# A change to a kernel

A Trainium2 kernel in raw Bass. Each change is traced through the code before it is run; then its result is given, and at the end why.

## The inputs

From the reference program:

~~~python
D_MODEL = 1024
BATCH = 1
SEQ = 512
DEPTH = 2
DEC_BATCH = 8
DEC_SEQ = 1
PAST_LEN = 256
PAGE_SIZE = 128
D_PLE = 256
N_AB_LAYERS = (DEPTH + 1) // 2
N_C_LAYERS = DEPTH // 2
H_A = 8
HD_A = 64
D_A = H_A * HD_A
D_B = D_MODEL - D_A
CONV_B = 3
D_RNN = D_MODEL
N_BLK_C = 8
BS_C = D_RNN // N_BLK_C
CONV_C = 4
LRU_C = 8.0
D_FF = 2816
Q_BLOCK = 128
N_NORMS = 7
EPS = 1e-6
NEG = -1e30
D_IN_AB = 3 * D_A + H_A + 3 * D_B
AB_SPLITS = (D_A, 2 * D_A, 3 * D_A, 3 * D_A + H_A, 3 * D_A + H_A + D_B, 3 * D_A + H_A + 2 * D_B)
kernel_name = 'fox_conv_rglru_hybrid_step'
~~~

The reference program's inputs, by name, type and shape:

~~~text
x_prompt: float32 [1, 512, 1024]
x_sample: float32 [8, 1, 1024]
p_prompt: float32 [2, 1, 512, 256]
p_sample: float32 [2, 8, 1, 256]
cache_k: float32 [20, 1, 128, 8, 64]
cache_v: float32 [20, 1, 128, 8, 64]
cache_logf: float32 [20, 1, 128, 8]
state_conv_b: float32 [8, 1, 2, 512]
state_conv_c: float32 [8, 1, 3, 1024]
state_h_c: float32 [8, 1, 1024]
page_table: int32 [8, 2]
norms: float32 [2, 7, 1024]
ffn1_wi: float32 [2, 1024, 5632]
ffn1_wo: float32 [2, 2816, 1024]
ffn2_wi: float32 [2, 1024, 5632]
ffn2_wo: float32 [2, 2816, 1024]
ple_w_pe: float32 [2, 256, 1024]
ple_w_pg: float32 [2, 1024, 1024]
ab_w_in: float32 [1, 1024, 3080]
ab_b_f: float32 [1, 8]
ab_conv_w: float32 [1, 3, 512]
ab_w_out: float32 [1, 1024, 1024]
c_w_in: float32 [1, 1024, 2048]
c_conv_w: float32 [1, 4, 1024]
c_conv_b: float32 [1, 1024]
c_w_rg: float32 [1, 8, 128, 128]
c_b_rg: float32 [1, 1024]
c_w_ig: float32 [1, 8, 128, 128]
c_b_ig: float32 [1, 1024]
c_lam: float32 [1, 1024]
c_w_out: float32 [1, 1024, 1024]
~~~

## The kernel

This version passes the check below. Parts that the changes do not touch are left out, as marked.

~~~python
import math
from contextlib import ExitStack
import numpy as np
import concourse.bass as bass
from concourse import mybir
F32 = mybir.dt.float32
F32R = mybir.dt.float32r
I32 = mybir.dt.int32
ALU = mybir.AluOpType
ACT = mybir.ActivationFunctionType
AXX = mybir.AxisListType.X
P = 128
D = 1024
KC = D // P
SEQ, DEC = 512, 8
TOK = SEQ + DEC
HALF = TOK // 2
# ... lines 18 to 24 stand in the diff
CB, CC = 3, 4
# ... lines 26 to 28 left out
PAST = PAGES * PAGE
BH = DEC * HEADS
NN = 7
EPS = 1e-6
NEG = -1e30
# ... lines 34 to 40 stand in the diff
_at = 0
for _name, _n in (("norm", DEPTH * NN * KC), ("bf", 1), ("convb_w", CB * AC), ("convc_w", CC * KC),
# ... lines 43 to 54 left out
C_TILES = [("xr", 4), ("gates", 0), ("xr", 5), ("gates", 1), ("xr", 6), ("gates", 2), ("xr", 7), ("gates", 3),
           ("gt", 2), ("gates", 4), ("gt", 3), ("gates", 5), ("gt", 4), ("gates", 6), ("gt", 5), ("gates", 7),
# ... lines 57 to 74 stand in the diff
            js = [self.job[name] for name in names]
            for j, a in zip(js, [self.acc[j] for j in js[1:] + js[:1]]):
                self.acc[j] = a
        self.turn = [self.acc[:j].count(a) for j, a in enumerate(self.acc)]
# ... lines 79 to 85 stand in the diff
    pl = Plan()
    def first_group(s, units):
# ... lines 88 to 94 left out
        pl.add_job(f"{s}.first1.1", units[1])
        pl.add_job(f"{s}.first2.1", units[2])
# ... lines 97 to 104 stand in the diff
        pl.add_job(f"{s}.out0")
        pl.add_job(f"{s}.out1", f"{s}.out0")
        for pair in LAST_PAIRS:
            pl.add_job(f"{s}.{pair}.0")
        pl.add_job(f"{s + 1}.post0")
        for pair in LAST_PAIRS:
# ... lines 111 to 131 stand in the diff
            pl.add_unit(f"{s}.pe{m}", ("ple_w_pe", layer, 0, PLE_K, [col(m, 4)]))
# ... lines 133 to 139 left out
        pl.add_job(f"{s}.gate6")
# ... lines 141 to 147 stand in the diff
        gate0, c0, x0 = (f0 + HEADS + n * D_A for n in range(3))
# ... lines 149 to 204 left out
        for unit, job in (("xr6", "xr4"), ("gt2", "xr6"), ("gt4", "gt2"), ("gt6", "gt4"), ("out2", "gt6"),
                          ("out4", "gt7")):
            pl.early[pl.unit[f"{s}.{unit}"]] = f"{s}.{job}"
    for layer in range(DEPTH):
# ... lines 209 to 213 left out
PLAN = make_plan()
S_AB, S_C = 1, 5
# ... lines 216 to 220 left out
HALVED = PLAN.unit[f"{S_C}.out6"]
def trunk(nc, weights, params_d, const_d, x_d, p_d, kpages_d, vpages_d, lfpages_d, table_d,
# ... lines 223 to 230 stand in the diff
        def sb(name, shape, dt=F32):
            return ctx.enter_context(nc.sbuf_tensor(name, shape, dt))
        def sem(name):
            return ctx.enter_context(nc.semaphore(name))
        def overlay(*groups):
            made, most = [], 0
            for group in groups:
                with ExitStack() as own:
                    made += [own.enter_context(nc.sbuf_tensor(n, s, dt)) for n, s, dt in group]
                    most = max(most, sum(4 * math.prod(s[1:]) for _, s, _ in group))
            sb("under_" + groups[0][0][0], [P, (most + 63) // 4])
            return made
# ... lines 243 to 251 stand in the diff
        mean_of = sb("mean_of", [P, P])
# ... lines 253 to 255 left out
        rs_pre = sb("rs_pre", [P, TOK])
        rs_post = sb("rs_post", [P, TOK])
        xsum = sb("xsum", [P, TOK])
        ysum = sb("ysum", [P, TOK])
# ... lines 260 to 266 stand in the diff
        y, ring, v_tok, xi = overlay(
# ... lines 268 to 280 stand in the diff
             ("conv", [P, AC, TOK], F32), ("sc", [P, QB, SEQ], F32), ("pt", [P, QB, SEQ], F32),
# ... lines 282 to 299 left out
        def par(name, i=0, n=1, parts=P):
            at = PARAMS[name][0] + i
            return params[0:parts, at:at + n]
# ... lines 303 to 306 left out
        def pre_gain(s, c):
            return gain(s, (0, 2, 4, 6)[s % 4], c)
# ... lines 309 to 314 left out
        def cols(ap, half):
            return ap[:, half * HALF:(half + 1) * HALF]
        def two(ap):
            return ap.rearrange("p (a n) -> p a n", a=2)
        def half_of(ap, half):
            return ap[:, :, half * HALF:(half + 1) * HALF]
# ... lines 321 to 324 left out
        def acc_of(name):
            return acc[PLAN.acc[J[name]]]
# ... lines 327 to 336 left out
        def tile_of(j):
# ... lines 338 to 348 stand in the diff
        hi_ready, lo_ready = sem("hi_ready"), sem("lo_ready")
        acc_ready = sem("acc_ready")
        drained = [sem(f"drained{i}") for i in range(ACCS)]
        consts_made = sem("consts_made")
        half_made, nl_act, nl_made = sem("half_made"), sem("nl_act"), sem("nl_made")
# ... lines 354 to 359 left out
        silu_ready, h_ready = sem("silu_ready"), sem("h_ready")
        hidh_ready, hidl_ready = sem("hidh_ready"), sem("hidl_ready")
# ... lines 362 to 378 left out
        swapped_loaded = [sem(f"swapped_loaded{c}") for c in range(AC)]
# ... lines 380 to 386 stand in the diff
            j = J[name_or_j] if isinstance(name_or_j, str) else name_or_j
            eng.wait_ge(acc_ready, j + 1)
        def wait_drained(eng, name):
            eng.wait_ge(drained[PLAN.acc[J[name]]], PLAN.turn[J[name]] + 1)
        def drains(ins, name):
            ins.then_inc(drained[PLAN.acc[J[name]]], 1)
# ... lines 393 to 406 left out
        def wait_first(eng, s, i):
            for half in range(2):
                wait_drained(eng, f"{s}.first{i // 2}.{half}")
        @block.sync
        def _(sp):
# ... lines 412 to 418 stand in the diff
                    if i == 0 and n == 0:
                        sp.dma_start(params[:, gains], params_d[:, gains]).then_inc(in_gains, 16)
                    c = 2 * i + n
# ... lines 422 to 432 stand in the diff
            sp.wait_ge(y_stored, 16 * KC)
        @block.gpsimd
        def _(pool):
# ... lines 436 to 545 left out
        def _(act):
            order = [0]
            def chained(ins):
                order[0] += 1
                ins.then_inc(act_order, 1)
# ... lines 551 to 565 stand in the diff
                nc.scalar.activation(w_hi[n][:, part], raw(n)[:, part], ACT.Copy)\
                    .then_inc(quarter_hi if i < 3 else hi_ready, 1)
# ... lines 568 to 653 left out
            def hidden(s, j):
                g, up = gu_of(s, j)[:, 0, :], gu_of(s, j)[:, 1, :]
                if s == 0 and j == 0:
                    done(f"{s}.u0")
                if s % 4 and j < 3:
                    wait_first(act, s, 2 * j)
                else:
                    wait_drained(act, f"{s}.g{j}")
# ... lines 662 to 669 stand in the diff
                    wait_job(act, f"{POSTS[POSTS.index(s + 1) - 1]}.post1")
                nc.scalar.activation(ysq[1] if m else ysum[:, :], y[:, m, :], ACT.Square).then_inc(ysq_ready, 1)
            def square_pair(s, pair):
                n = LAST_PAIRS.index(pair[:5]) + 3 * int(pair[-1])
                wait_drained(act, f"{s}.{pair}")
# ... lines 675 to 681 left out
            def out_squares(s):
# ... lines 683 to 689 left out
                done(f"{s}.out23.0")
# ... lines 691 to 702 stand in the diff
                chained(nc.scalar.activation(xsq[0][0:HEADS, :], t[0][0:HEADS, :], ACT.Abs))
                nc.scalar.activation(xsq[1][0:HEADS, :], xsq[0][0:HEADS, :], ACT.Exp, scale=-1.0).then_inc(f_exp, 1)
                act.wait_ge(in_params, 16)
# ... lines 706 to 884 left out
        def _(dve):
            order = [0]
            def chained(ins):
                order[0] += 1
                ins.then_inc(dve_order, 1)
                dve.wait_ge(dve_order, order[0])
# ... lines 891 to 906 stand in the diff
# ... lines 907 to 1115 left out
            def scaled(out, name):
                wait_job(dve, name)
                drains(nc.vector.tensor_tensor(two(out), tile_of(J[name]), two(rs_pre[:, :]), ALU.mult), name)
            def hidden(s, j):
# ... lines 1120 to 1126 stand in the diff
                else:
                    if s == 0 and j == 0:
                        done(f"{s}.u0")
                    scaled(g, f"{s}.g{j}")
# ... lines 1131 to 1136 stand in the diff
                dve.wait_ge(h_ready, tile)
# ... lines 1138 to 1143 stand in the diff
                out = half_of(y[:, at:at + 2, :], half)
                wait_job(dve, name)
                drains(nc.vector.tensor_tensor(out, tile_of(J[name]), out, ALU.add) if IS_FFN(s) else
# ... lines 1147 to 1171 left out
            def old_taps():
                state = par("state_c", 0, KC * (CC - 1) * DEC).rearrange("p (c j b) -> p c j b", c=KC, j=CC - 1)
                w = lambda j: par("convc_w", j * KC, KC).unsqueeze(2).broadcast_to([P, KC, DEC])
                product = t[0][:, 0:KC * DEC].rearrange("p (c b) -> p c b", c=KC)
                chained(nc.vector.tensor_tensor(state[:, :, 0, :], state[:, :, 0, :], w(0), ALU.mult))
                for j in range(1, CC - 1):
# ... lines 1178 to 1199 stand in the diff
                    name = f"{s}.dec_s{i}"
# ... lines 1201 to 1203 left out
                    if i == STEPS - 1:
                        chained(ins)
                        ins = nc.vector.tensor_tensor(dtmp[:, :], acc_of(name)[0:BH, 1, 0:DEC], same_b, ALU.mult)
# ... lines 1207 to 1253 left out
                def softmax(h):
                    for qb in range(QB):
# ... lines 1256 to 1263 left out
                        ins = nc.vector.scalar_tensor_tensor(
# ... lines 1265 to 1509 left out
        def _(pe):
            def claim(j):
                if PLAN.turn[j]:
                    pe.wait_ge(drained[PLAN.acc[j]], PLAN.turn[j])
                return acc[PLAN.acc[j]]
            def chunk(a, slot, at, hi, lo, first, last, width=P):
                for n, (w, m) in enumerate(((w_hi, hi), (w_hi, lo), (w_lo, hi))):
                    for half in range(2):
                        ins = nc.tensor.matmul(a[0:width, half, 0:HALF], w[slot][:, at:at + width],
                                               m[:, half * HALF:(half + 1) * HALF],
                                               start=first and n == 0, stop=last and n == 2)
                return ins
# ... lines 1522 to 1524 left out
            def tile(name, n, ks, at, inp, wait=None, width=P, after=None):
                j = J[name]
                a = claim(j)
# ... lines 1528 to 1534 stand in the diff
            def wait_unit(n):
                pe.wait_ge(lo_ready, n + 1)
            def pair(s, names, unit, ks=KC, tiles=2, inp=None):
                n = U[f"{s}.{unit}"]
                wait_unit(n)
                for i, name in enumerate(names):
                    tile(f"{s}.{name}", n, ks, lambda c: (c * tiles + i) * P, inp or act_in)
            def k_outer(jobs, units, inp, wait_hi, wait_lo, chunks=range(KC), before_last=lambda: None):
                accs = [claim(j) for j in jobs]
                def product(n, c, w, part, start, stop):
# ... lines 1545 to 1551 stand in the diff
                    unit = units[n // 2]
# ... lines 1553 to 1587 left out
            def half_pair(name, unit, half, inp, wait_hi=None, wait_lo=None, before=None):
# ... lines 1589 to 1593 left out
                for c in range(KC):
# ... lines 1595 to 1599 left out
                    hi, lo = cols(hi, half), cols(lo, half)
                    for k, (w, part, wait) in enumerate(((w_hi, hi, wait_hi), (w_lo, hi, None), (w_hi, lo, wait_lo))):
                        if wait is not None:
# ... lines 1603 to 1609 stand in the diff
                n = U[f"{s}.out2"]
# ... lines 1611 to 1629 left out
            def begin_whole(s):
# ... lines 1631 to 1643 left out
                if s:
# ... lines 1645 to 1669 stand in the diff
                accs = [claim(J[f"{s}.out0"]), claim(J[f"{s}.out1"])]
                wait_unit(n)
                def halves(i, w, part, start, stop):
# ... lines 1673 to 1686 stand in the diff
                for kind, i in order:
                    hi, lo = inp(chunks[i])
# ... lines 1689 to 1858 left out
            def recurrent(s):
                begin(s, "xr0")
                for kind, c in C_TILES:
                    n = U[f"{s}.{'ri' if kind == 'gates' else kind}{c // 2 * 2}"]
                    wait_unit(n)
                    if kind == "gates":
# ... lines 1865 to 1871 stand in the diff
# ... lines 1872 to 1890 left out
def kernel(**inputs):
# ... lines 1892 to 1902 left out
    stream = np.empty(PLAN.size, f32)
    for _, at, size, (array, layer, k0, ks, ranges) in PLAN.units:
# ... lines 1905 to 1907 left out
    blocks = {
        "norm": by_chunk(a["norms"]),
        "bf": np.concatenate([a["ab_b_f"][0], np.zeros(P - HEADS, f32)]),
        "convb_w": by_chunk(a["ab_conv_w"][0]), "convc_w": by_chunk(a["c_conv_w"][0]),
        "convc_b": by_chunk(a["c_conv_b"][0]), "b_rg": by_chunk(a["c_b_rg"][0]),
        "b_ig": by_chunk(a["c_b_ig"][0]), "lam": by_chunk(a["c_lam"][0]),
# ... lines 1914 to 1938 left out
    for name, value in host.items():
        value = np.ascontiguousarray(value)
        arrays[f"in_{name}"] = value
        args.append(nc.dram_tensor(f"in_{name}", value.shape, mybir.dt.from_np(value.dtype), kind="ExternalInput").ap())
# ... lines 1943 to 1962 left out
~~~

## The check

Each version is built for the chip and then run in the instruction-level simulator with its race detector on. The run must end, and the outputs must be finite and agree with the reference within bounds. A version can fail by a data race, a semaphore race, a deadlock, NaN or inf, wrong values, a read of memory that it has not written, or a refusal by the build. The simulator fills memory that was never written with NaN and refuses most reads of bytes that still belong to an earlier tile.

## Change 1, to the kernel above

~~~diff
--- before.py
+++ after.py
@@ -18,7 +18,8 @@
 DEPTH = 2
 D_FF = 2816
 FT = D_FF // P
-HID = (14, FT - 14)
+PHASES = ((0, 7), (7, 14), (14, FT))
+ROWS = max(b - a for a, b in PHASES)
 HEADS, HD = 8, 64
 AC = HEADS * HD // P
 D_A = HEADS * HD
@@ -34,7 +35,11 @@
 QB = SEQ // P
 ACCS = 4
 UNIT = 2048
-SLOTS = 3
+ARENA = 3 * UNIT
+QUAD = 2 * P
+SUMS = 7 * QUAD
+LOADS = 5
+FORMS = 6
 RING = 4
 STEPS = DEC * PAGES // RING
 PARAMS = {}
@@ -57,18 +62,32 @@
            ("gt", 6), ("gt", 7)]
 LAST_PAIRS = ("out23", "out45", "out67")
 SUBS = 4 * DEPTH
+FIRST_SUM = lambda s: 6 if s % 4 else 5
 class Plan:
     def __init__(self):
         self.job, self.units, self.unit, self.last_of, self.early, self.size = {}, [], {}, {}, {}, 0
+        self.loads, self.top, self.last_of_sums = [], 0, {}
     def add_job(self, name, unit=None):
         self.job[name] = len(self.job)
         if unit is not None:
             self.last_of[unit] = name
     def add_unit(self, name, what):
-        size = what[3] * sum(b - a for a, b in what[4])
-        self.unit[name] = len(self.units)
-        self.units.append((name, self.size, size, what))
-        self.size += P * size
+        self.place(name, [what], UNIT)
+    def place(self, name, pieces, span):
+        start = -(-self.top // UNIT) * UNIT if span == UNIT else self.top
+        if start + span > ARENA:
+            start = 0
+        self.top = start + span
+        sizes = [what[3] * sum(b - a for a, b in what[4]) for what in pieces]
+        self.unit[name] = len(self.loads)
+        self.loads.append((name, self.size, sum(sizes), start, span, len(pieces)))
+        for what, size in zip(pieces, sizes):
+            self.units.append((name, self.size, size, what))
+            self.size += P * size
+    def blockers(self, n):
+        at, span = self.loads[n][3:5]
+        return [m for m in range(max(0, n - 8), n)
+                if self.loads[m][3] < at + span and at < self.loads[m][3] + self.loads[m][4]]
     def share_accs(self, turned):
         self.acc = [j % ACCS for j in range(len(self.job))]
         for names in turned:
@@ -79,7 +98,7 @@
     def refills(self):
         split_at = {self.unit[u] + 2: job for u, job in self.last_of.items()}
         split_at.update(self.early)
-        return {split_at[n]: n for n in range(2, len(self.units))}
+        return {split_at[n]: n for n in range(2, len(self.loads)) if n in split_at}
 def col(i, n=1):
     return (i * P, (i + n) * P)
 def make_plan():
@@ -97,8 +116,9 @@
         pl.early[pl.unit[units[2]]] = f"{s}.first0.0"
     def out_tiles(s, what, ks):
         for m in range(KC):
-            pl.add_unit(f"{s}.part{m}", (*what, 0, ks, [col(m)]))
-            pl.add_job(f"{s}.part{m}", f"{s}.part{m}")
+            if m % 2 == 0:
+                pl.add_unit(f"{s}.part{ks[0]}.{m}", (*what, ks[0], ks[1] - ks[0], [col(m, 2)]))
+            pl.add_job(f"{s}.part{ks[0]}.{m}", f"{s}.part{ks[0]}.{m - 1}" if m % 2 else None)
     def out_pairs(s, what, k0=0):
         for m in range(0, KC, 2):
             pl.add_unit(f"{s}.out{m}", (*what, k0, KC, [col(m, 2)]))
@@ -111,21 +131,33 @@
             pl.add_job(f"{s}.{pair}.1", f"{s}.out{pair[3]}")
         pl.early[pl.unit[f"{s}.out6"]] = f"{s}.out23.0"
     def ffn(s, name, layer):
-        for half, k0 in enumerate((0, HID[0])):
-            for j in range(k0, k0 + HID[half]):
-                pl.add_unit(f"{s}.in{j}", (name + "_wi", layer, 0, KC, [col(j), col(FT + j)]))
-            j0 = k0
-            if half == 0 and s % 4:
+        w = (name + "_wi", layer)
+        for a, b in PHASES:
+            for j in range(a, b):
+                if j < FIRST_SUM(s):
+                    pl.add_unit(f"{s}.in{j}", (*w, 0, KC, [col(j), col(FT + j)]))
+                else:
+                    pl.place(f"{s}.sums{j}", [(*w, 6, 2, [col(j)]), (*w, 4, 2, [col(j)]),
+                                              (*w, 6, 2, [col(FT + j)]), (*w, 4, 2, [col(FT + j)])], SUMS)
+                    pl.place(f"{s}.plain{j}", [(*w, 0, 4, [col(j), col(FT + j)])], UNIT // 2)
+            j0 = a
+            if a == 0 and s % 4:
                 first_group(s, [f"{s}.in0", f"{s}.in1", f"{s}.in2"])
                 j0 = 3
-            for j in range(j0, k0 + HID[half]):
+            for j in range(j0, b):
+                if j >= FIRST_SUM(s):
+                    for part in "bac":
+                        pl.add_job(f"{s}.{part}{j}")
+                    pl.add_job(f"{s}.d{j}")
+                    pl.last_of_sums[f"{s}.plain{j}"] = f"{s}.d{j}"
+                    continue
                 if j == 0:
                     pl.add_job(f"{s}.pre")
                 pl.add_job(f"{s}.g{j}")
                 pl.add_job(f"{s}.u{j}", f"{s}.in{j}")
-            if half == 0:
-                out_tiles(s, (name + "_wo", layer), HID[0])
-        out_pairs(s, (name + "_wo", layer), HID[0])
+            if b < FT:
+                out_tiles(s, (name + "_wo", layer), (a, b))
+        out_pairs(s, (name + "_wo", layer), PHASES[-1][0])
     def ple(s, layer):
         gate = lambda m: pl.add_unit(f"{s}.gate{m}", ("ple_w_pg", layer, 0, KC, [col(m, 2)]))
         def embed(m):
@@ -141,7 +173,7 @@
         pl.add_job(f"{s}.gate7", f"{s}.gate6")
         embed(4)
         if s + 1 < SUBS:
-            pl.early[len(pl.units)] = f"{s}.gate6"
+            pl.early[len(pl.loads)] = f"{s}.gate6"
     def ab(s):
         w = ("ab_w_in", 0, 0, KC)
         f0 = 3 * D_A
@@ -223,8 +255,11 @@
           y_o, k_o, v_o, logf_o, cx_o, cbstate_o, xr_o, ccstate_o, h_o):
     J, U = PLAN.job, PLAN.unit
     REFILL = PLAN.refills()
-    n_units = len(PLAN.units)
-    last_job = [J[PLAN.last_of[name]] for name, *_ in PLAN.units]
+    n_units = len(PLAN.loads)
+    is_sums = lambda n: PLAN.loads[n][4] == SUMS
+    sums_count = lambda n: sum(is_sums(m) for m in range(n + 1))
+    last_job = [None if is_sums(n) else J[{**PLAN.last_of, **PLAN.last_of_sums}[PLAN.loads[n][0]]]
+                for n in range(n_units)]
     ch_rows = nc.dram_tensor("ch_rows", (HEADS, SEQ), F32, kind="Internal").ap()
     ctx = ExitStack()
     with ctx:
@@ -243,9 +278,10 @@
         x = sb("x", [P, KC, TOK])
         act_hi = sb("act_hi", [P, KC, TOK], F32R)
         act_lo = sb("act_lo", [P, KC, TOK], F32R)
-        w_hi = [sb(f"w_hi{i}", [P, UNIT], F32R) for i in range(SLOTS)]
-        w_raw, w_lo = zip(*(overlay([(f"raw{i}", [P, UNIT], F32)], [(f"w_lo{i}", [P, UNIT], F32R)])
-                            for i in range(SLOTS)))
+        hi_arena = sb("w_hi", [P, ARENA], F32R)
+        raw_arena, lo_arena = overlay([("raw", [P, ARENA], F32)], [("w_lo", [P, ARENA], F32R)])
+        w_hi, w_raw, w_lo = ([m[:, at:at + span] for _, _, _, at, span, _ in PLAN.loads]
+                             for m in (hi_arena, raw_arena, lo_arena))
         params = sb("params", [P, N_PARAMS])
         half_norm = sb("half_norm", [P, DEPTH * NN * KC])
         const = sb("const", [P, N_CONST])
@@ -260,7 +296,8 @@
         xsq = [sb(f"xsq{i}", [P, TOK]) for i in range(2)]
         ysq_both = sb("ysq", [P, 2, TOK])
         ysq = [ysq_both[:, i, :] for i in range(2)]
-        t = [sb(f"t{i}", [P, TOK]) for i in range(2)]
+        t_both = sb("t", [P, 2 * TOK])
+        t = [t_both[:, i * TOK:(i + 1) * TOK] for i in range(2)]
         lru = sb("lru", [P, 4 * KC])
         xr_tail = sb("xr_tail", [P, KC, CC - 1 + DEC])
         h_tail = sb("h_tail", [P, KC, 1 + DEC])
@@ -268,13 +305,15 @@
             [("y", [P, KC, TOK], F32)],
             [("ring", [P, RING, D_A], F32), ("v_tok", [P, QB, D_A], F32)],
             [("xi", [P, KC, TOK], F32)])
-        (hid_hi, hid_lo, gu0, gu1,
+        (hid_hi, hid_lo, gu0, gu1, form_hi, form_lo, _, form_raw,
          p_raw, p_hi, p_lo, sig,
          q, k, v, conv, sc, pt, ckb, logf, ch, cq, nmx, den, rden, cx_tail,
          qbd, kqbd, sT, dlf, dch, ds, dsn, pT, onew, dnmx, dden, dtmp,
          lru_a, lru_v, gt, xc_hi, xc_lo) = overlay(
-            [("hid_hi", [P, HID[0], TOK], F32R), ("hid_lo", [P, HID[0], TOK], F32R),
-             ("gu0", [P, 2, TOK], F32), ("gu1", [P, 2, TOK], F32)],
+            [("hid_hi", [P, ROWS, TOK], F32R), ("hid_lo", [P, ROWS, TOK], F32R),
+             ("gu0", [P, 2, TOK], F32), ("gu1", [P, 2, TOK], F32),
+             ("form_hi", [P, FORMS, TOK], F32R), ("form_lo", [P, FORMS, TOK], F32R)],
+            [("under_form_lo", [P, 2 * ROWS + 4 + FORMS, TOK], F32), ("form_raw", [P, FORMS, TOK], F32)],
             [("p_raw", [P, PLE_K, TOK], F32), ("p_hi", [P, PLE_K, TOK], F32R), ("p_lo", [P, PLE_K, TOK], F32R),
              ("sig", [P, KC, TOK], F32)],
             [("q", [P, AC, TOK], F32), ("k", [P, AC, TOK], F32), ("v", [P, AC, TOK], F32),
@@ -338,11 +377,13 @@
             return acc[PLAN.acc[j]][:, :, 0:HALF]
         in_x = [sem(f"in_x{c}") for c in range(KC)]
         in_gains, in_params, in_const, in_table = (sem(n) for n in ("in_gains", "in_params", "in_const", "in_table"))
-        raw_loaded = [sem(f"raw_loaded{i}") for i in range(SLOTS)]
+        raw_loaded = [sem(f"raw_loaded{i}") for i in range(LOADS)]
         quarter_loaded = [[sem(f"quarter_loaded{n}_{i}") for i in range(3)] + [raw_loaded[n]] for n in range(2)]
         quarter_hi, quarter_lo = sem("quarter_hi"), sem("quarter_lo")
         half_hi, half_lo = sem("half_hi"), sem("half_lo")
         p_loaded = sem("p_loaded")
+        sums_made, sums_used, one_copied = sem("sums_made"), sem("sums_used"), sem("one_copied")
+        form_made, formh_ready, forml_ready = sem("form_made"), sem("formh_ready"), sem("forml_ready")
         ring_loaded = sem("ring_loaded")
         spare_loaded = sem("spare_loaded")
         lf_loaded = sem("lf_loaded")
@@ -380,7 +421,23 @@
         dve_order, act_order = sem("dve_order"), sem("act_order")
         block = ctx.enter_context(nc.Block())
         def raw(n, size=UNIT):
-            return w_raw[n % SLOTS][:, 0:size]
+            return w_raw[n][:, 0:size]
+        def wait_raw(eng, n):
+            eng.wait_ge(raw_loaded[n % LOADS], 16 * (n // LOADS + 1))
+        def split_size(n):
+            return SUMS if is_sums(n) else PLAN.loads[n][2]
+        def quad(n, i, count=1):
+            return w_raw[n][:, i * QUAD:(i + count) * QUAD]
+        def blocks(c, half):
+            return half_of(y[:, c:c + 2, :], half)
+        def form_of(i):
+            if i < FORMS:
+                return form_hi[:, i, :], form_lo[:, i, :]
+            return act_hi[:, 4, :], act_lo[:, 4, :]
+        def row_of(j):
+            return j - max(a for a, b in PHASES if a <= j)
+        def form_count(s, n):
+            return 11 * (s // 2) + n
         def gu_of(s, j):
             return gu[j] if s % 4 and j < 3 else gu[(j - 3) % 2 if s % 4 else j % 2]
         def wait_job(eng, name_or_j):
@@ -412,7 +469,7 @@
             gains = slice(*(PARAMS["norm"][0] + i for i in (0, DEPTH * NN * KC)))
             for i in range(4):
                 for n in range(2):
-                    at, size = PLAN.units[n][1:3]
+                    at, size = PLAN.loads[n][1:3]
                     part = slice(i * size // 4, (i + 1) * size // 4)
                     sp.dma_start(raw(n)[:, part], weights[at:at + P * size].rearrange("(p n) -> p n", p=P)[:, part])\
                         .then_inc(quarter_loaded[n][i], 16)
@@ -422,11 +479,17 @@
                     sp.dma_start(x[:, c, :], x_d[:, c, :]).then_inc(in_x[c], 16)
             sp.dma_start(params[:, gains.stop:], params_d[:, gains.stop:]).then_inc(in_params, 16)
             for n in range(2, n_units):
-                at, size = PLAN.units[n][1:3]
-                if n >= SLOTS:
-                    sp.wait_ge(acc_ready, last_job[n - SLOTS] + 1)
-                sp.dma_start(raw(n, size), weights[at:at + P * size].rearrange("(p n) -> p n", p=P))\
-                    .then_inc(raw_loaded[n % SLOTS], 16)
+                at, size, pieces = PLAN.loads[n][1], PLAN.loads[n][2], PLAN.loads[n][5]
+                before = PLAN.blockers(n)
+                jobs = [last_job[m] for m in before if not is_sums(m)]
+                if jobs:
+                    sp.wait_ge(acc_ready, max(jobs) + 1)
+                sums = [m for m in before if is_sums(m)]
+                if sums:
+                    sp.wait_ge(sums_used, sums_count(max(sums)))
+                sp.dma_start(raw(n, size).rearrange("p (q n) -> p q n", q=pieces),
+                             weights[at:at + P * size].rearrange("(q p n) -> p q n", q=pieces, p=P))\
+                    .then_inc(raw_loaded[n % LOADS], 16)
             for m in range(KC):
                 sp.wait_ge(ple_x, KC * (DEPTH - 1) + m + 1)
                 sp.dma_start(y_o[:, m, :], x[:, m, :]).then_inc(y_stored, 16)
@@ -551,15 +614,17 @@
                 act.wait_ge(act_order, order[0])
             def done(name):
                 if name in REFILL:
-                    n = REFILL[name]
-                    size = PLAN.units[n][2]
-                    act.wait_ge(raw_loaded[n % SLOTS], 16 * (n // SLOTS + 1))
-                    at = 0
-                    if n == HALVED:
-                        at = size // 2
-                        nc.scalar.activation(w_hi[n % SLOTS][:, 0:at], raw(n, at), ACT.Copy).then_inc(half_hi, 1)
-                    nc.scalar.activation(w_hi[n % SLOTS][:, at:size], raw(n, size)[:, at:size], ACT.Copy)\
-                        .then_inc(hi_ready, 1)
+                    split(REFILL[name])
+            def split(n):
+                size = split_size(n)
+                wait_raw(act, n)
+                if is_sums(n):
+                    act.wait_ge(sums_made, sums_count(n))
+                at = 0
+                if n == HALVED:
+                    at = size // 2
+                    nc.scalar.activation(w_hi[n][:, 0:at], raw(n, at), ACT.Copy).then_inc(half_hi, 1)
+                nc.scalar.activation(w_hi[n][:, at:size], raw(n, size)[:, at:size], ACT.Copy).then_inc(hi_ready, 1)
             def split_quarter(n, i):
                 part = slice(i * UNIT // 4, (i + 1) * UNIT // 4)
                 act.wait_ge(quarter_loaded[n][i], 16)
@@ -662,8 +727,36 @@
                 nc.scalar.activation(g, g, ACT.Silu).then_inc(silu_ready, 1)
                 if s or j:
                     done(f"{s}.u{j}")
+                if j == FIRST_SUM(s) - 1:
+                    last_forms(s)
                 act.wait_ge(h_ready, FT * (s // 2) + j + 1)
-                nc.scalar.activation(hid_hi[:, j if j < HID[0] else j - HID[0], :], up, ACT.Copy).then_inc(hidh_ready, 1)
+                nc.scalar.activation(hid_hi[:, row_of(j), :], up, ACT.Copy).then_inc(hidh_ready, 1)
+            def forms(s, first, last):
+                for made, i, raw_form in ((1, 3, blocks(4, 0)), (2, 0, two(form_raw[:, 0, :])),
+                                          (3, 1, two(form_raw[:, 1, :])), (4, 2, two(form_raw[:, 2, :])),
+                                          (1, 4, blocks(6, 0)), (1, 5, blocks(6, 1)))[first:last]:
+                    act.wait_ge(form_made, 5 * (s // 2) + made)
+                    nc.scalar.activation(two(form_hi[:, i, :]), raw_form, ACT.Copy).then_inc(formh_ready, 1)
+            def last_forms(s):
+                wait_job(act, f"{s}.u{FIRST_SUM(s) - 1}")
+                act.wait_ge(form_made, 5 * (s // 2) + 5)
+                nc.scalar.activation(act_hi[:, 4, :], y[:, 4, :], ACT.Copy).then_inc(formh_ready, 1)
+                for c in range(4):
+                    nc.scalar.activation(act_hi[:, c, :], y[:, c, :], ACT.Copy).then_inc(formh_ready, 1)
+            def sum_hid_hi(s, j):
+                act.wait_ge(h_ready, FT * (s // 2) + j + 1)
+                nc.scalar.activation(hid_hi[:, row_of(j), :], gu_of(s, j)[:, 1, :], ACT.Copy).then_inc(hidh_ready, 1)
+            def sum_hidden(s, j, previous):
+                g = gu_of(s, j)[:, 0, :]
+                wait_job(act, f"{s}.b{j}")
+                nc.scalar.activation(cols(g, 0), acc_of(f"{s}.b{j}")[:, 0, 0:HALF], ACT.Copy).then_inc(one_copied, 1)
+                if previous:
+                    sum_hid_hi(s, j - 1)
+                n = U[f"{s}.sums{j}"] + 2
+                split(n)
+                split(n + 1)
+                wait_drained(act, f"{s}.c{j}")
+                nc.scalar.activation(g, g, ACT.Silu).then_inc(silu_ready, 1)
             def squares(s, m):
                 wait_drained(act, f"{s}.out{m}")
                 if POSTS.index(s + 1):
@@ -691,12 +784,20 @@
                 square_pair(s, "out45.0")
                 square_pair(s, "out67.0")
             def ffn(s):
-                for j in range(HID[0]):
-                    hidden(s, j)
-                for m in range(KC):
-                    done(f"{s}.part{m}")
-                for j in range(HID[0], FT):
-                    hidden(s, j)
+                for a, b in PHASES:
+                    for j in range(a, b):
+                        if j >= FIRST_SUM(s):
+                            sum_hidden(s, j, j > max(a, FIRST_SUM(s)))
+                            continue
+                        hidden(s, j)
+                        if j == FIRST_SUM(s) - 3:
+                            forms(s, 0, 1)
+                        if j == FIRST_SUM(s) - 2:
+                            forms(s, 1, 6)
+                    sum_hid_hi(s, b - 1)
+                    if b < FT:
+                        for m in range(KC):
+                            done(f"{s}.part{a}.{m}")
                 out_squares(s)
             def attention(s):
                 act.wait_ge(f_z, 1)
@@ -891,16 +992,34 @@
             def done(name):
                 if name in REFILL:
                     n = REFILL[name]
-                    size = PLAN.units[n][2]
-                    at = 0
-                    if n == HALVED:
-                        at = size // 2
-                        dve.wait_ge(half_hi, 1)
-                        nc.vector.tensor_tensor(w_lo[n % SLOTS][:, 0:at], raw(n, at),
-                                                w_hi[n % SLOTS][:, 0:at].bitcast(F32), ALU.subtract).then_inc(half_lo, 1)
-                    dve.wait_ge(hi_ready, n + 1)
-                    nc.vector.tensor_tensor(w_lo[n % SLOTS][:, at:size], raw(n, size)[:, at:size],
-                                            w_hi[n % SLOTS][:, at:size].bitcast(F32), ALU.subtract).then_inc(lo_ready, 1)
+                    if is_sums(n):
+                        two_sums(n)
+                        third_sum(n)
+                        fourth_sum(n)
+                    split_low(n)
+            def started(ins):
+                order[0] += 1
+                ins.then_inc(dve_order, 1)
+                return order[0]
+            def two_sums(n):
+                wait_raw(dve, n)
+                pairs = lambda ap: ap.rearrange("p (a n) -> p a n", a=2)
+                chained(nc.vector.tensor_tensor(pairs(quad(n, 4, 2)), pairs(quad(n, 1, 2)),
+                                                quad(n, 3).unsqueeze(1).broadcast_to([P, 2, QUAD]), ALU.add))
+            def third_sum(n):
+                chained(nc.vector.tensor_tensor(quad(n, 6), quad(n, 5), quad(n, 1), ALU.add))
+            def fourth_sum(n):
+                nc.vector.tensor_tensor(quad(n, 3), quad(n, 6), quad(n, 0), ALU.add).then_inc(sums_made, 1)
+            def split_low(n):
+                size, at = split_size(n), 0
+                if n == HALVED:
+                    at = size // 2
+                    dve.wait_ge(half_hi, 1)
+                    nc.vector.tensor_tensor(w_lo[n][:, 0:at], raw(n, at),
+                                            w_hi[n][:, 0:at].bitcast(F32), ALU.subtract).then_inc(half_lo, 1)
+                dve.wait_ge(hi_ready, n + 1)
+                nc.vector.tensor_tensor(w_lo[n][:, at:size], raw(n, size)[:, at:size],
+                                        w_hi[n][:, at:size].bitcast(F32), ALU.subtract).then_inc(lo_ready, 1)
             def log1p(e, parts, tmp, between=lambda: None):
                 a, b = tmp
                 chained(nc.vector.tensor_scalar(a, e, 2.0, None, ALU.add))
@@ -1120,7 +1239,7 @@
                 both_out = gu_of(s, j)
                 g, up = both_out[:, 0, :], both_out[:, 1, :]
                 tile = FT * (s // 2) + j + 1
-                row = j if j < HID[0] else j - HID[0]
+                row = row_of(j)
                 if s % 4 and j < 3:
                     for i in (2 * j, 2 * j + 1):
                         wait_first(dve, s, i)
@@ -1131,6 +1250,8 @@
                     scaled(up, f"{s}.u{j}")
                     if s or j:
                         done(f"{s}.u{j}")
+                    if j == FIRST_SUM(s) - 1:
+                        last_forms(s)
                     wait_drained(dve, f"{s}.u{j}")
                 dve.wait_ge(silu_ready, tile)
                 nc.vector.tensor_tensor(up, up, g, ALU.mult).then_inc(h_ready, 1)
@@ -1138,6 +1259,91 @@
                 dve.wait_ge(hidh_ready, tile)
                 nc.vector.tensor_tensor(hid_lo[:, row, :], up, hid_hi[:, row, :].bitcast(F32), ALU.subtract)\
                     .then_inc(hidl_ready, 1)
+            def stream(s, chunks):
+                for c in chunks:
+                    ins = nc.vector.scalar_tensor_tensor(out=y[:, c, :], in0=x[:, c, :], scalar=pre_gain(s, c),
+                                                         in1=rs_pre[:, :], op0=ALU.mult, op1=ALU.mult)
+                if chunks[-1] == KC - 1:
+                    ins.then_inc(form_made, 1)
+            def differences(s):
+                made = 5 * (s // 2)
+                n1, t3, n2 = (two(form_raw[:, i, :]) for i in range(3))
+                dve.wait_ge(form_made, made + 1)
+                nc.vector.tensor_tensor(n1, blocks(4, 0), blocks(4, 1), ALU.subtract).then_inc(form_made, 1)
+                nc.vector.tensor_tensor(t3, blocks(6, 1), blocks(4, 1), ALU.subtract).then_inc(form_made, 1)
+                dve.wait_ge(form_made, made + 2)
+                nc.vector.scalar_tensor_tensor(out=n2, in0=n1, scalar=-1.0, in1=blocks(6, 1),
+                                               op0=ALU.mult, op1=ALU.subtract).then_inc(form_made, 1)
+            def low_form(s, n, out, raw_form, hi):
+                dve.wait_ge(formh_ready, form_count(s, n + 1))
+                nc.vector.tensor_tensor(out, raw_form, hi.bitcast(F32), ALU.subtract).then_inc(forml_ready, 1)
+            def first_low(s):
+                low_form(s, 0, two(form_lo[:, 3, :]), blocks(4, 0), two(form_hi[:, 3, :]))
+                made = 5 * (s // 2) + 4
+                dve.wait_ge(form_made, made)
+                dve.wait_ge(forml_ready, form_count(s, 1))
+                nc.vector.tensor_tensor(two(y[:, 4, :]), two(form_raw[:, 2, :]), blocks(6, 0), ALU.add)\
+                    .then_inc(form_made, 1)
+                dve.wait_ge(form_made, made + 1)
+            def difference_lows(s):
+                for i in range(3):
+                    low_form(s, 1 + i, form_lo[:, i, :], form_raw[:, i, :], form_hi[:, i, :])
+            def block_lows(s):
+                for i in range(2):
+                    low_form(s, 4 + i, two(form_lo[:, 4 + i, :]), blocks(6, i), two(form_hi[:, 4 + i, :]))
+            def last_forms(s):
+                low_form(s, 6, act_lo[:, 4, :], y[:, 4, :], act_hi[:, 4, :])
+                for c in range(4):
+                    low_form(s, 7 + c, act_lo[:, c, :], y[:, c, :], act_hi[:, c, :])
+            def sum_halves(s, j):
+                return [t_both[:, i * HALF:(i + 1) * HALF] for i in range(4)]
+            def last_sums(s, j):
+                up = gu_of(s, j)[:, 1, :]
+                wait_job(dve, f"{s}.d{j}")
+                wait_drained(dve, f"{s}.a{j}")
+                drains(nc.vector.tensor_tensor(two(up), tile_of(J[f"{s}.d{j}"]), two(t_both[:, TOK:2 * TOK]),
+                                               ALU.subtract), f"{s}.d{j}")
+            def sum_product(s, j):
+                g, up = gu_of(s, j)[:, 0, :], gu_of(s, j)[:, 1, :]
+                wait_drained(dve, f"{s}.d{j}")
+                dve.wait_ge(silu_ready, FT * (s // 2) + j + 1)
+                nc.vector.tensor_tensor(up, up, g, ALU.mult).then_inc(h_ready, 1)
+            def sum_low(s, j):
+                tile = FT * (s // 2) + j + 1
+                dve.wait_ge(h_ready, tile)
+                dve.wait_ge(hidh_ready, tile)
+                row = row_of(j)
+                nc.vector.tensor_tensor(hid_lo[:, row, :], gu_of(s, j)[:, 1, :], hid_hi[:, row, :].bitcast(F32),
+                                        ALU.subtract).then_inc(hidl_ready, 1)
+            def sum_hidden(s, j, previous):
+                n = U[f"{s}.sums{j}"] + 2
+                a, b, c = (acc_of(f"{s}.{part}{j}")[:, :, 0:HALF] for part in "abc")
+                g = gu_of(s, j)[:, 0, :]
+                u2, u4, u3, v = sum_halves(s, j)
+                if previous:
+                    last_sums(s, j - 1)
+                if is_sums(n):
+                    two_sums(n)
+                if previous:
+                    sum_product(s, j - 1)
+                if is_sums(n):
+                    third_sum(n)
+                    fourth_sum(n)
+                dve.wait_ge(one_copied, sums_count(n - 2))
+                drains(nc.vector.tensor_tensor(u2, b[:, 1, :], cols(g, 0), ALU.add), f"{s}.b{j}")
+                wait_job(dve, f"{s}.a{j}")
+                wait_drained(dve, f"{s}.b{j}")
+                mark = started(nc.vector.tensor_tensor(two(t_both[:, HALF:3 * HALF]), a,
+                                                       u2.unsqueeze(1).broadcast_to([P, 2, HALF]), ALU.add))
+                if previous:
+                    sum_low(s, j - 1)
+                dve.wait_ge(dve_order, mark)
+                drains(nc.vector.tensor_tensor(v, a[:, 0, :], u3, ALU.add), f"{s}.a{j}")
+                split_low(n)
+                wait_job(dve, f"{s}.c{j}")
+                nc.vector.tensor_tensor(cols(g, 0), c[:, 0, :], cols(g, 0), ALU.add)
+                drains(nc.vector.tensor_tensor(cols(g, 1), c[:, 1, :], u4, ALU.add), f"{s}.c{j}")
+                split_low(n + 1)
             def out_pair(s, pair):
                 name = f"{s}.{pair}"
                 half, at = int(pair[-1]), int(pair[3])
@@ -1178,22 +1384,40 @@
                     chained(nc.vector.tensor_tensor(product, state[:, :, j, :], w(j), ALU.mult))
                     chained(nc.vector.tensor_tensor(state[:, :, 0, :], state[:, :, 0, :], product, ALU.add))
             def ffn(s):
-                for j in range(HID[0]):
-                    hidden(s, j)
-                    if s == 0 and j == 6:
-                        dve.wait_ge(in_params, 16)
-                        nc.vector.tensor_scalar(half_norm[:, :], par("norm", 0, DEPTH * NN * KC), 0.5, None, ALU.mult)\
-                            .then_inc(half_made, 1)
-                        old_taps()
-                    if s == S_AB + 1 and j == 6:
-                        decay_rates()
-                for m in range(KC):
-                    name = f"{s}.part{m}"
-                    wait_job(dve, name)
-                    drains(nc.vector.tensor_copy(two(y[:, m, :]), tile_of(J[name])), name)
-                    done(name)
-                for j in range(HID[0], FT):
-                    hidden(s, j)
+                begun = FIRST_SUM(s) - 4
+                prepare = {begun: [lambda: stream(s, range(0, 4))], begun + 1: [lambda: stream(s, range(4, KC))],
+                           begun + 2: [lambda: differences(s), lambda: first_low(s)],
+                           begun + 3: []}
+                for a, b in PHASES:
+                    for j in range(a, b):
+                        if j >= FIRST_SUM(s):
+                            sum_hidden(s, j, j > max(a, FIRST_SUM(s)))
+                            continue
+                        if j == begun + 3:
+                            difference_lows(s)
+                            block_lows(s)
+                        hidden(s, j)
+                        for step in prepare.get(j, []):
+                            step()
+                    last_sums(s, b - 1)
+                    sum_product(s, b - 1)
+                    sum_low(s, b - 1)
+                    if b == FT:
+                        continue
+                    for m in range(KC):
+                        name = f"{s}.part{a}.{m}"
+                        out = two(y[:, m, :])
+                        wait_job(dve, name)
+                        drains(nc.vector.tensor_copy(out, tile_of(J[name])) if a == 0 else
+                               nc.vector.tensor_tensor(out, tile_of(J[name]), out, ALU.add), name)
+                        done(name)
+                        if s == 0 and a == 0 and m == 2:
+                            dve.wait_ge(in_params, 16)
+                            nc.vector.tensor_scalar(half_norm[:, :], par("norm", 0, DEPTH * NN * KC), 0.5, None,
+                                                    ALU.mult).then_inc(half_made, 1)
+                            old_taps()
+                        if s == S_AB + 1 and a == 0 and m == 2:
+                            decay_rates()
                 outputs(s)
             def attention(s):
                 def key_scores(i):
@@ -1528,7 +1752,7 @@
                 for c in range(ks):
                     if wait is not None:
                         wait(c)
-                    ins = chunk(a, n % SLOTS, at(c), *inp(c), c == 0, c == ks - 1, width)
+                    ins = chunk(a, n, at(c), *inp(c), c == 0, c == ks - 1, width)
                     if after is not None:
                         after(c)
                 ins.then_inc(acc_ready, 1)
@@ -1545,7 +1769,7 @@
                     unit = units[n // 2]
                     at = (2 * c + n % 2) * P
                     for half in range(2):
-                        ins = nc.tensor.matmul(accs[n][:, half, 0:HALF], w[unit % SLOTS][:, at:at + P],
+                        ins = nc.tensor.matmul(accs[n][:, half, 0:HALF], w[unit][:, at:at + P],
                                                part[:, half * HALF:(half + 1) * HALF], start=start, stop=stop)
                     return ins
                 def wait_split(c, n, quarter, ready):
@@ -1603,7 +1827,7 @@
                             wait(c)
                         for n in range(2):
                             at = (2 * c + n) * P
-                            ins = nc.tensor.matmul(accs[:, n, 0:HALF], w[unit % SLOTS][:, at:at + P], part,
+                            ins = nc.tensor.matmul(accs[:, n, 0:HALF], w[unit][:, at:at + P], part,
                                                    start=c == 0 and k == 0, stop=c == KC - 1 and k == 2)
                 ins.then_inc(acc_ready, 1)
             def last_pairs(s, inp, begun=0):
@@ -1645,25 +1869,67 @@
                     wait_unit(n + 1)
                     tile(f"{s}.g1", n + 1, KC, lambda c: 2 * c * P, act_in)
                 tile(f"{s}.u1", n + 1, KC, lambda c: (2 * c + 1) * P, act_in)
+            def sum_pair(s, j):
+                n = U[f"{s}.sums{j}"]
+                wait_unit(n)
+                def seven(out, at, form, ready, stop):
+                    if j == FIRST_SUM(s):
+                        pe.wait_ge(forml_ready, form_count(s, ready))
+                    hi, lo = (two(m) for m in form_of(form))
+                    for k, (w, m) in enumerate(((w_hi, hi), (w_hi, lo), (w_lo, hi))):
+                        for i in range(2):
+                            ins = nc.tensor.matmul(out, w[n][:, at * QUAD + i * P:at * QUAD + (i + 1) * P], m[:, i, :],
+                                                   start=k == 0 and i == 0, stop=stop and k == 2 and i == 1)
+                    return ins
+                def plain(out, m, half, start):
+                    for c in range(4):
+                        if j == FIRST_SUM(s) and start is None:
+                            pe.wait_ge(forml_ready, form_count(s, 8 + c))
+                        at = (2 * c + m) * P
+                        for k, (w, part) in enumerate(((w_hi, act_hi), (w_hi, act_lo), (w_lo, act_hi))):
+                            ins = nc.tensor.matmul(out, w[n + 1][:, at:at + P], cols(part[:, c, :], half),
+                                                   start=bool(start) and c == 0 and k == 0, stop=c == 3 and k == 2)
+                    return ins
+                b = claim(J[f"{s}.b{j}"])
+                seven(b[:, 0, 0:HALF], 1, 3, 1, True)
+                seven(b[:, 1, 0:HALF], 6, 2, 4, True).then_inc(acc_ready, 1)
+                a = claim(J[f"{s}.a{j}"])
+                seven(a[:, 0, 0:HALF], 5, 0, 4, True)
+                seven(a[:, 1, 0:HALF], 4, 1, 4, True).then_inc(acc_ready, 1)
+                c = claim(J[f"{s}.c{j}"])
+                seven(c[:, 0, 0:HALF], 0, 4, 5, False)
+                seven(c[:, 1, 0:HALF], 3, 5, 6, False)
+                d = claim(J[f"{s}.d{j}"])
+                seven(d[:, 0, 0:HALF], 2, 6, 7, False).then_inc(sums_used, 1)
+                wait_unit(n + 1)
+                plain(c[:, 0, 0:HALF], 0, 0, None)
+                plain(c[:, 1, 0:HALF], 0, 1, False).then_inc(acc_ready, 1)
+                plain(d[:, 0, 0:HALF], 1, 0, False)
+                plain(d[:, 1, 0:HALF], 1, 1, True).then_inc(acc_ready, 1)
             def ffn(s):
                 if s % 4:
                     begin(s, "in0")
                 else:
                     begin_whole(s)
-                for j in range(3 if s % 4 else 2, HID[0]):
+                for j in range(3 if s % 4 else 2, FIRST_SUM(s)):
                     pair(s, [f"g{j}", f"u{j}"], f"in{j}")
                 inp = parts(hid_hi, hid_lo)
                 hidden_ready = lambda k0: lambda c: pe.wait_ge(hidl_ready, FT * (s // 2) + k0 + c + 1)
-                for m in range(KC):
-                    n = U[f"{s}.part{m}"]
-                    wait_unit(n)
-                    tile(f"{s}.part{m}", n, HID[0], lambda c: c * P, inp, wait=None if m else hidden_ready(0))
-                for j in range(HID[0], FT):
-                    pair(s, [f"g{j}", f"u{j}"], f"in{j}")
+                for a, b in PHASES:
+                    for j in range(max(a, FIRST_SUM(s)), b):
+                        sum_pair(s, j)
+                    if b == FT:
+                        continue
+                    for m in range(KC):
+                        n = U[f"{s}.part{a}.{m // 2 * 2}"]
+                        wait_unit(n)
+                        tile(f"{s}.part{a}.{m}", n, b - a, lambda c: (2 * c + m % 2) * P, inp,
+                             wait=None if m else hidden_ready(a))
                 n = U[f"{s}.out0"]
                 wait_unit(n)
                 for m in range(2):
-                    tile(f"{s}.out{m}", n, KC, lambda c: (2 * c + m) * P, inp, wait=None if m else hidden_ready(HID[0]))
+                    tile(f"{s}.out{m}", n, KC, lambda c: (2 * c + m) * P, inp,
+                         wait=None if m else hidden_ready(PHASES[-1][0]))
                 last_pairs(s, inp)
             def mixer_out(s, n0, chunks, order, inp=act_in):
                 n = U[f"{s}.out0"]
@@ -1673,14 +1939,14 @@
                     c = chunks[i]
                     for m in range(2):
                         for half in range(2):
-                            ins = nc.tensor.matmul(accs[m][:, half, 0:HALF], w[n % SLOTS][:, (2 * c + m) * P:][:, 0:P],
+                            ins = nc.tensor.matmul(accs[m][:, half, 0:HALF], w[n][:, (2 * c + m) * P:][:, 0:P],
                                                    cols(part, half), start=start, stop=stop)
                         if stop:
                             ins.then_inc(acc_ready, 1)
                 def third(i, w, part, start, stop):
                     c = chunks[i]
                     for m in range(2):
-                        ins = nc.tensor.matmul(accs[2][:, m, 0:HALF], w[(n + 1) % SLOTS][:, (2 * c + m) * P:][:, 0:P],
+                        ins = nc.tensor.matmul(accs[2][:, m, 0:HALF], w[n + 1][:, (2 * c + m) * P:][:, 0:P],
                                                cols(part, 0), start=start, stop=stop)
                     if stop:
                         ins.then_inc(acc_ready, 1)
@@ -1865,7 +2131,7 @@
                         pe.wait_ge(xcl_ready, c + 1)
                         for i, gate in enumerate("ri"):
                             a = claim(J[f"{s}.{gate}{c}"])
-                            chunk(a, n % SLOTS, (2 * (c % 2) + i) * P, xc_hi[:, c % 4, :], xc_lo[:, c % 4, :], True, True)\
+                            chunk(a, n, (2 * (c % 2) + i) * P, xc_hi[:, c % 4, :], xc_lo[:, c % 4, :], True, True)\
                                 .then_inc(acc_ready, 1)
                     else:
                         tile(f"{s}.{kind}{c}", n, KC, lambda k: (2 * k + c % 2) * P, act_in)
~~~

### Trace

1. Diff, hunk by hunk.
- Constants: `PHASES` (0,7),(7,14),(14,22), so `ROWS` = 8; `ARENA` 6144 columns, `SUMS` 1792, `LOADS` 5.
- `Plan`: `place` is a circular allocator, `blockers` finds overlaps, `refills` skips loads without a trigger.
- `out_tiles`, `ffn` plan: paired `part` units; `sums`/`plain` loads with jobs b, a, c, d.
- Buffers: one hi arena, one raw/lo arena, `t_both`, `form_hi`, `form_lo`, and `form_raw` aliasing `form_lo`.
- Semaphores: five `raw_loaded`; new `sums_made`, `sums_used`, `one_copied`, `form_made`, `formh_ready`, `forml_ready`.
- Sync: waits on blockers, multi-piece DMA.
- ACT: `split`, `forms`, `last_forms`, `sum_hidden`. DVE: sums, forms, `sum_hidden`, parts into `y`. PE: `sum_pair`, slot indices replaced by load indices.

2. Is the algebra right? Pieces give q0=A12, q1=A11, q2=A22, q3=A21 (row 1 is gate, row 2 is up; K blocks are chunks 4–5 and 6–7). `two_sums` makes q4=A11+A21 and q5=A22+A21; then q6=q5+A11, and q3 becomes q6+A12. The forms are n1=B11−B12, t3=B22−B12, n2=B12−B11−B22, and y4=n2+B21.
- Gate half 0: c0+b0 = A12·B21 + A11·B11. Correct.
- Gate half 1: c1+b0+b1+a0. The A21 and A22 terms cancel, leaving A11·B12 + A12·B22.
- u3 = b0+b1+a1 = −A21·B11 + A22(B12−B11−B22); d0−u3 = A21·B11 + A22·B21. v = u3+a0 = −(A21·B12 + A22·B22), and it is subtracted.
`stream` already multiplies by `rs_pre`, so leaving `scaled` out for these tiles is consistent. The t slots are u2, u4, u3, v at 0..3, and `t_both[:, TOK:2*TOK]` is u3, v. The values hold.

3. PSUM groups. c0 and c1 lie in the two halves of one accumulator; `seven` starts each, and `plain` continues with start None/False. d0 starts in `seven`, d1 with `plain(..., True)`. The Trainium skill's PSUM page says that a start clears its whole bank. `seven` issues one start per output. With four accumulators in the eight banks, each half is its own bank, so no partial is lost.

4. Arena. s=0: in0..in4 at 0, 2048, 4096, 0, 2048; sums5 4096–5888; plain5 would end at 6912, so it goes to 0–1024; sums6 1024–2816; plain6 2816–3840. Later cycles are 0/1792/2816/4608; some phases first place a pair at 2048/3840. Can load n+5 share a `raw_loaded` increment with an unfinished load n? Five consecutive alternating loads need at least 3·1024+2·1792=6656 > 6144, and in every transition tried the overlap arrives by n+4. Sync waits for `acc_ready` or `sums_used` of the overlapped load, hence after its data landed and was consumed. Only full multiples of 16 are waited for. No foreign increment meets a wait.

5. Does `sums_used` cover all reads of a sums load? It rides on `seven(d...)`, the seventh product and last reader; the plain half is covered by d's `acc_ready`. `last_job` is None only for sums, which `is_sums` filters out.

6. Split order. u{F−2} triggers sums F, u{F−1} plain F. `sum_hidden(j)` handles U+2 and U+3 on both engines: the next pair, or part 0 and part 2 at a phase end, or out0 and out2 at j=21. Then part jobs 1, 3, 5, 7 trigger part 4, part 6, sums7, plain7. `hi_ready` and `lo_ready` stay in load order. In `done`, DVE makes the sums, ACT waits `sums_made`, DVE waits `hi_ready`: no cycle.

7. Deadlock in a middle trip, j=8. PE finishes b8 and a8; ACT copies b0 after `wait_job`; DVE waits d7, drains it, waits raw of sums9 (blocked at most by work of pair 7 or 8), multiplies tile 7 and finishes the sums. ACT then does hid_hi 7, split sums9, split plain9. Could `split(n + 1)` wait on PE, and PE on ACT? Where plain8 lands on sums7 (start 2048: plain8 1792–2816, sums7 2048–3840), it needs `sums_used` of 7. PE reaches that using accumulators drained in earlier tiles or parts; d's predecessor is drained before `two_sums`. That question closes.

8. Form counters. `form_made` takes 5 steps: stream, n1, t3, n2, y4. `formh_ready` takes 1+3+2+1+4 = 11, and the lows follow the same order. PE thresholds 1, 4, 4, 4, 5, 6, 7 and 8..11 match. ACT `forms` runs after hidden F−3 and F−2; DVE produces after the same tiles. Overwriting y chunk 4 destroys B11 and B12: `dve.wait_ge(forml_ready, form_count(s, 1))` and the `form_made` wait follow all its readers, ACT's through `formh_ready`.

9. `form_raw` lies at rows 2·8+4+6=26, exactly `form_lo`. Is n2 lost too early? y4 is formed in `first_low`; the in-place lows come in the next tile, each after its hi copy. Rows 3–5 are never raw. `act_hi` is rewritten only after `wait_job(act, u{F-1})`, and `act_lo` after `formh_ready`, so PE has finished.

10. gu and t hazards. g(j) is copied over after ACT's own wait for h of j−2. `up` is rewritten after `sum_low(j-2)`. u2 is read after `wait_drained(b)`, u3 after `mark`, v after `wait_drained(a)`. The gate half 0 add has no increment, but the next instruction on that strict FIFO queue carries c's drain; the vector page describes the pipe emptying before the next op starts. Hid rows for phase 1 are written only after d7, behind all phase 0 parts on PE.

11. `y` as partial. Phase 0 copies into it after all form reads; phase 1 adds; `out_pair` adds last. `half_norm` and `old_taps` move to part m=2, still before outputs. ACT's side of `decay_rates` is left out.

12. Space and legality. The ffn overlay was 28+4 rows and is now 16+4+12=32; arenas equal three slots; t is unchanged. New DVE operands are SBUF, or one PSUM input each: `b` with g, `a` with u2, `c`, `d`.

13. Moved layout. `hid_lo` now starts at row 8 and gu at row 16, over earlier sublayers' buffers. ffn writes follow its own jobs, which need the previous output. Early writers into the tail rows from gpsimd stand in omitted lines and are not judged.

14. Weighing. No printed line yields a failure. The riskiest access is the y chunk 4 overwrite, closed by `dve.wait_ge(forml_ready, form_count(s, 1))`; the residual risk is unseen overlay users. The forecast is a pass.

Verdict before the run: it passes the check (chance of passing: 73 in 100).

### Result

The version passed the check. It also gave the right result on a Trainium2 chip.

## Why change 1 passed

A near version deadlocked:

~~~text
DeadlockException: Deadlock detected!
simulate(): machine quiescent with 17 timeline(s) still parked — deadlock:
  core 0 I-1496: parked on SemWait { wait: SyncWait { sync_type: semaphore, id: 131, ant_name: Some("form_made"), wait_mode: sem_ge_imm, wait_value: Some(1), wait_reg: None }, receive_overhead_ns: 8 }
  core 0 I-3661: parked on SemWait { wait: SyncWait { sync_type: semaphore, id: 137, ant_name: Some("hi_ready"), wait_mode: sem_ge_imm, wait_value: Some(5), wait_reg: None }, receive_overhead_ns: 7 }
[cut]
~~~

From that version to this one:

~~~diff
--- before.py
+++ after.py
@@ -174,5 +174,5 @@
         embed(4)
         if s + 1 < SUBS:
-            pl.early[len(pl.units)] = f"{s}.gate6"
+            pl.early[len(pl.loads)] = f"{s}.gate6"
     def ab(s):
         w = ("ab_w_in", 0, 0, KC)
@@ -732,8 +732,8 @@
                 act.wait_ge(h_ready, FT * (s // 2) + j + 1)
                 nc.scalar.activation(hid_hi[:, row_of(j), :], up, ACT.Copy).then_inc(hidh_ready, 1)
-            def forms(s):
-                for n, (made, i, raw_form) in enumerate((
-                        (1, 3, blocks(4, 0)), (2, 0, two(form_raw[:, 0, :])), (3, 1, two(form_raw[:, 1, :])),
-                        (4, 2, two(form_raw[:, 2, :])), (1, 4, blocks(6, 0)), (1, 5, blocks(6, 1)))):
+            def forms(s, first, last):
+                for made, i, raw_form in ((1, 3, blocks(4, 0)), (2, 0, two(form_raw[:, 0, :])),
+                                          (3, 1, two(form_raw[:, 1, :])), (4, 2, two(form_raw[:, 2, :])),
+                                          (1, 4, blocks(6, 0)), (1, 5, blocks(6, 1)))[first:last]:
                     act.wait_ge(form_made, 5 * (s // 2) + made)
                     nc.scalar.activation(two(form_hi[:, i, :]), raw_form, ACT.Copy).then_inc(formh_ready, 1)
@@ -791,6 +791,8 @@
                             continue
                         hidden(s, j)
-                        if j == FIRST_SUM(s) - 4:
-                            forms(s)
+                        if j == FIRST_SUM(s) - 3:
+                            forms(s, 0, 1)
+                        if j == FIRST_SUM(s) - 2:
+                            forms(s, 1, 6)
                     sum_hid_hi(s, b - 1)
                     if b < FT:
~~~

The easiest place to break is the cross-engine order of `forms` on ACT. `forms(s, 0, 1)` waits for `form_made` 1, incremented by `stream(s, range(4, KC))`, which DVE runs after its `hidden` for tile `begun + 1`, that is `FIRST_SUM(s) - 3`.

The near version called all six forms after ACT's tile `FIRST_SUM(s) - 4`. For s=0 that is tile 1. ACT parks on `form_made` 1, before its own `hidden` 2. DVE must finish tile 2 before it reaches that `stream`. In tile 2 `done(f"{s}.u2")` splits load 4 and waits for `hi_ready` 5. ACT's matching split lies behind the parked wait. The message shows these two waits, `form_made` 1 and `hi_ready` 5; their engines are likely ACT and DVE, since it names none. The `pl.early` line differs too: `len(pl.units)` counts pieces, so in `ple` it named a wrong load, but it plays no part in these two waits, which stand in the first `ffn`.

Here `if j == FIRST_SUM(s) - 3:` puts the first form after ACT's tile 2, and `if j == FIRST_SUM(s) - 2:` puts the rest after tile 3. There DVE's `differences` supplies 2, 3 and 4, and its `first_low` needs only the first form. The deciding rule comes from the code and message: a wait must not stand, on its engine, before work that the signalling engine needs first.

The trace in hindsight. Step 8 decided it: "ACT `forms` runs after hidden F−3 and F−2; DVE produces after the same tiles". It states the protecting order but does not run the cycle with `hi_ready`, and step 14 names the y chunk 4 overwrite as riskiest instead.

Step 10 rests too much on "the pipe emptying before the next op starts": the vector page says this, but adds that a next op that is not held starts earlier, and that the drain is no visibility fence. The simulator and the chip run passed; the unsignalled add remains unproven by that page.

Step 3 rests on the unprinted accumulator shape; steps 11 and 13 leave omitted lines unjudged. The result settles these doubts for the tested run only.

To carry over. When work on one engine's queue is moved between tiles and waits for another engine's product, list what that engine must finish first, and check that none of it waits on something later in the first queue.
